# A change to a kernel

A Trainium2 kernel in raw Bass. Each change is traced through the code before it is run; then its result is given, and at the end why.

## The inputs

From the reference program:

~~~python
D_MODEL = 1024
BATCH = 1
SEQ = 256
DEPTH = 1
PLE_DIM = 256
BRANCH_WIDTH = D_MODEL // 2
N_BRANCH = 3
FOX_HEAD_DIM = 64
FOX_HEADS = BRANCH_WIDTH // FOX_HEAD_DIM
FOX_WIDTH = FOX_HEADS * FOX_HEAD_DIM
FOX_BLOCK = 128
SC_WIDTH = BRANCH_WIDTH
SC_KERNEL = 3
DN_HEAD_DIM = 128
DN_HEADS = BRANCH_WIDTH // DN_HEAD_DIM
DN_WIDTH = DN_HEADS * DN_HEAD_DIM
DN_CONV = 4
DN_CHUNK = 64
D_FF = 128 * ((8 * D_MODEL // 3 + 127) // 128)
FFN_CONV = 3
EPS = 1e-6
IN_SIZES = (3 * FOX_WIDTH, FOX_HEADS, 3 * SC_WIDTH, 3 * DN_WIDTH, DN_HEADS, DN_HEADS, DN_WIDTH, N_BRANCH * D_MODEL)
IN_WIDTH = sum(IN_SIZES)
DEPTH_2 = 2
CHUNK = 64
N_EVEN = (DEPTH_2 + 1) // 2
N_ODD = DEPTH_2 // 2
RMS_EPS = 1e-6
DIFF_HEADS = 4
DIFF_HEAD_DIM = 64
DIFF_V_DIM = 2 * DIFF_HEAD_DIM
DIFF_WIDTH = DIFF_HEADS * DIFF_V_DIM
Q_BLOCK = 128
POOL_WINDOWS = (2, 4, 8, 16)
POOL_GROUPS = len(POOL_WINDOWS)
POOL_WIDTH = D_MODEL // 2
POOL_GROUP_DIM = POOL_WIDTH // POOL_GROUPS
GLA_HEADS = 4
def setup_inputs(seed=0):
    out = dict(first_inputs(seed))
    for name, value in second_inputs(seed + 1).items():
        if name != "x":
            out[name + "_2"] = value
    return out
def setup_inputs(seed=0):
    import zlib
    import numpy as np
    out = dict(_drawn_inputs(seed))
    spreads = {}
    factors = {'fox_q_gain': 8.0,
     'fox_k_gain': 8.0,
     'dn_norm_gain': 6.541,
     'g_ffn': 3.455,
     'g_ple': 200.0,
     'norm_ffn_2': 2.971,
     'norm_final_2': 22.958,
     'ab_lambda_2': 5.118,
     'ab_subln_2': 31.518,
     'gla_b_gk_2': 3.81,
     'gla_norm_2': 200.0,
     'pool_scale_2': 6.47}
    for name, (base, spread) in spreads.items():
        noise = np.random.default_rng([zlib.crc32(name.encode()), seed]).standard_normal(out[name].shape)
        drawn = base * np.exp(spread * noise) if base else spread * noise
        out[name] = jnp.asarray(drawn.astype(out[name].dtype))
    for name, factor in factors.items():
        out[name] = (out[name] * factor).astype(out[name].dtype)
    return out
~~~

## The kernel

This version passes the check below. Parts that the changes do not touch are left out, as marked.

~~~python
import math
from contextlib import ExitStack
import concourse.bass as bass
from concourse import mybir
P = 128
ALU = mybir.AluOpType
ACT = mybir.ActivationFunctionType
AX = mybir.AxisListType
F32 = mybir.dt.float32
F32R = mybir.dt.float32r
# ... lines 11 to 16 stand in the diff
EPS = 1e-6
def build(nc, a):
    T, D = a["x"].shape[1:]
    TT = T // P
    KD = D // P
    FH, FD = a["b_fox_f"].shape[1], a["fox_q_gain"].shape[1]
    FW = FH * FD
    SW = a["sc_conv_w"].shape[2]
    DH, DV = a["dn_a_log"].shape[1], a["dn_norm_gain"].shape[1]
    DW = DH * DV
    NB = a["w_branch"].shape[1]
    BT = SW // P
    DFF = a["w_down"].shape[1]
    UPT = DFF // P
    PLE = a["w_ple"].shape[1]
    CH = 64
    NCH = T // CH
    LI = 0.8 - 0.6 * math.exp(0.0)
    GK = a["gla_w_gk_up_2"].shape[2]
    GR = a["gla_w_gk_up_2"].shape[1]
    GH, GV = a["gla_norm_2"].shape[1:]
    DFF2 = a["ffn_w2_2"].shape[1]
    POOLS = (2, 4, 8, 16)
    w_in = a["w_in"][0]
    o_fox, o_f = 0, 3 * FW
    o_sc = o_f + FH
    o_dn = o_sc + 3 * SW
    o_b = o_dn + 3 * DW
    o_a = o_b + DH
# ... lines 46 to 52 left out
    def add(kind, src, act, needs, groups, **more):
        free = [(g, taken[g]) for g in groups if more.get("first", True)]
        units.append(dict(kind=kind, src=src, act=act, needs=needs, free=free, **more))
# ... lines 56 to 60 left out
        before = [u for u in units if u["kind"] in "CB"]
        bank = 5 if before and before[-1]["kind"] == "C" and before[-1]["bank"] == 4 else 4
# ... lines 63 to 84 left out
    def last_product(u, add_, i):
# ... lines 86 to 99 left out
        else:
            turning[u] = (i, [after("g0"), ("x_half", 1 + sum(r[1][0] != "x_half" and r[1][1][0] == "x_half"
# ... lines 102 to 104 left out
        step("norm", i, 0)
        step(add_, u, 2)
        for pair in range(1, 4):
            step("norm", i, pair)
# ... lines 109 to 114 left out
    def weave(fill, mixed):
        pending = []
        halves_ = [(u, part, then) for u, *then in fill for part in range(2)]
        scale, credit, done = len(halves_) / sum(n for n, _ in mixed), 0.0, 0
# ... lines 119 to 171 left out
        bank, groups = (4, ["c4", "c5"]) if n < NB - 1 else (2 * g, [f"g{g}"])
# ... lines 173 to 354 left out
    def squared_relu_part(i, norm):
        n, rows_of = DFF2 // 256, {}
        for c in range(n + 1):
            if c < n:
                u = unit_c(a["ffn_w1_2"][i], 256 * c, "h", [("norm_lo", (norm + 1) * KD)])
# ... lines 360 to 374 left out
        last_product(rows_of[n - 1], "resid", norm + 1)
# ... lines 376 to 421 left out
    with ctx:
        def sb(name, shape, dt=F32):
            return ctx.enter_context(nc.sbuf_tensor(name, shape, dt))
        sems = {}
        def sem(name):
            if name not in sems:
                sems[name] = ctx.enter_context(nc.semaphore(name))
            return sems[name]
        with nc.sbuf_tensor("raw", [P, RAW, UNIT], F32) as raw:
            pass
        wlo = sb("low", [P, RAW, UNIT], F32R)
        whi = sb("whi", [P, SPLIT, UNIT], F32R)
# ... lines 434 to 436 left out
        with nc.sbuf_tensor("zhead", [P, 2 * BT, T], F32), nc.sbuf_tensor("zT", [P, BT, T], F32) as zT:
# ... lines 438 to 441 left out
        ps = ctx.enter_context(nc.psum_tensor("ps", [P, 8, 512], F32))
# ... lines 443 to 510 left out
        S = by(xs[:, 1, 0:512], DH)
# ... lines 512 to 549 left out
        def param(name, src, block, n):
            at = sum(k for b, _, k in sources if b == block)
            place[name] = (block, at)
            sources.append((block, src, n))
# ... lines 554 to 556 left out
        param("norm_ffn", as_rows(a["norm_ffn_2"], "i (k p) -> (i k) p"), 0, 2 * KD)
        param("gla_norm", as_rows(a["gla_norm_2"][0], "h (k p) -> (h k) p"), 0, KD)
        param("fox_gain", [a["fox_q_gain"], a["fox_k_gain"]], 0, 2)
        param("dn_gain", a["dn_norm_gain"], 0, 1)
        param("subln", a["ab_subln_2"], 0, 1)
        param("pool_scale", as_rows(a["pool_scale_2"][0], "(k p) -> k p"), 0, 4)
        param("sc_conv", as_rows(a["sc_conv_w"][0], "j (k p) -> (j k) p"), 0, 3 * BT)
        param("dn_conv", as_rows(a["dn_conv_w"][0], "j (k p) -> (j k) p"), 1, 4 * 3 * BT)
        for j in range(3):
            param(f"ffn_conv{j}", as_rows(a["ffn_conv_w"][0][j:j + 1], "j (k p) -> (j k) p"), (1, 2, 2)[j], 2 * UPT)
        def col(name, i):
            block, at = place[name]
            return colp[:, block, at + i:at + i + 1]
        def gain(i, k):
            return gcol0[:, k:k + 1] if i == 0 else col(gains[i][0], gains[i][1] + k)
        def cols(name, n, width):
            block, at = place[name]
            return colp[:, block, at:at + n].unsqueeze(2).to_broadcast([P, n, width])
        gains = [None, ("g_ffn", 0), ("g_ple", 0), ("norm_mix", 0), ("norm_ffn", 0),
                 ("norm_mix", KD), ("norm_ffn", KD)]
        n_rows, n_par = len(sources) + 3, 5
        groups = [(1, (2 * g, 2 * g + 1)) for g in range(4)] + [(0, tuple(range(4 * g, 4 * g + 4))) for g in range(2)]
        def turned(which, g):
            b, maps = groups[g]
            w = P * (b + 1)
            if which == 0:
                return [(i * w + kt * P, f, kt) for i, f in enumerate(maps) for kt in range(b + 1)]
            return [(i * w + kt * P, f // 2, kt) for i, f in enumerate(maps) if f % 2 == 0 for kt in range(b + 1)]
        att = [dict(q=fT[:, 0:4, :], k=fT[:, 4:8, :], S=S2, PT=PT2), dict(q=qkf[:, 0:4, :], k=qkf[:, 4:8, :], S=S2b, PT=PT2b)]
# ... lines 586 to 591 stand in the diff
        @block.sync
        def _(sp):
            for t in range(TT):
                sp.dma_start(x[:, t, :], a["x"][0][t * P:(t + 1) * P, :]).then_inc(sem(f"x_in{t}"), 16)
            for u in range(NU):
                if u >= RAW:
# ... lines 598 to 603 stand in the diff
                sp.dma_start(a["out"][0][t * P:(t + 1) * P, :], xs[:, t, :]).then_inc(sem("stored"), 16)
            sp.wait_ge(sem("stored"), 16 * TT)
        grow_bank, beta_bank, kk_banks = (6, 2), (7, 3), ((0, 1), (6, 7))
        made = {}
        single = [s[0] for s in order if s[0] in ("norm_first", "params", "dn_square", "dn_cum", "ple_p", "pool_mm")]
        single = {name: 1 + at for at, name in enumerate(single)}
        loaded = {"gmix": 16, "ple": 32, "pool": 64, "gla": 96, "nfin": 112}
        @block.gpsimd
        def _(pool):
            n = [0]
            def then(ins):
                n[0] += 1
                ins.then_inc(sem("constants"), 1)
                pool.wait_ge(sem("constants"), n[0])
            then(pool.memset(ident[:, :], 0.0))
            then(pool.affine_select(out=ident[:, :], in_=ident[:, :], compare_op=ALU.not_equal, fill=1.0,
                                    base=0, pattern=[[-1, P]], channel_multiplier=1))
            then(pool.memset(warm[:, :], 0.0))
            then(pool.memset(eps[:, :], EPS))
            made["ident"] = n[0]
            then(pool.memset(rows[:, :, :], 0.0))
            at = {}
            for b, src, k in sources:
                r = at.get(b, 0)
                if isinstance(src, list):
                    for i, j in ((0, 0), (0, 1), (1, 0), (1, 1)):
                        pool.dma_start(rows[r + i:r + i + 1, b, FD * j:FD * (j + 1)], src[i])\
                           .then_inc(sem("rows_in"), 16)
                else:
                    pool.dma_start(rows[r:r + k, b, :], src).then_inc(sem("rows_in"), 16)
# ... lines 634 to 664 left out
            src, sums = pu, (p1, p2, p3, p4)
            def chained(ins):
                n[0] += 1
                ins.then_inc(sem("constants"), 1)
                pool.wait_ge(sem("constants"), n[0])
            chained(pool.memset(pu[:, :, 0:W0], 0.0))
            for l, dst in enumerate(sums):
                s = 1 << l
                at = 2 * s - 1
                chained(pool.tensor_tensor(dst[:, l:4, at:E_], src[:, l:4, at:E_], src[:, l:4, at - s:E_ - s], ALU.add))
                src = dst
            for g, w in enumerate(POOLS):
                pool.tensor_tensor(pfix[:, g, :], sums[g][:, g, W0:W0 + 16], inv[:, g, :], ALU.mult)
                chained(pool.tensor_scalar(pr[:, g, 16:T], sums[g][:, g, W0 + 16:E_], 1.0 / w, None, ALU.mult))
            pool.tensor_tensor(pr[:, :, 16:T], pr[:, :, 16:T], pu[:, :, W0 + 16:E_], ALU.subtract)
            pool.tensor_tensor(pr[:, :, 0:16], pfix, pu[:, :, W0:W0 + 16], ALU.subtract).then_inc(sem("pool_r"), 1)
        @block.scalar
        def _(act):
            n = [0]
            def link(ins):
                n[0] += 1
                ins.then_inc(sem("act_own"), 1)
                act.wait_ge(sem("act_own"), n[0])
            roots = [0]
            def root(ap, scale):
                roots[0] += 1
                act.wait_ge(sem("root_in"), roots[0])
                act.activation(ap, ap, ACT.Sqrt, scale=scale, bias=eps[:, :]).then_inc(sem("root_out"), 1)
            def square_sums(parts_):
# ... lines 694 to 699 stand in the diff
                    act.wait_ge(sem("unit_done"), u - SPLIT + 1)
                act.activation(whi[:, u % SPLIT, :], raw[:, u % RAW, :], ACT.Copy).then_inc(sem("hi_done"), 1)
            def load_params(j):
                if j == 1:
                    act.dma_start(wsm[0][:, :, FH:NSM], rows_by_tile(w_in, 0, D, o_b, 2 * DH))\
                       .then_inc(sem("params_in"), 16)
                    return
                act.dma_start(bias16[:, 0:FH], a["b_fox_f"][0].partition_broadcast(P)).then_inc(sem("params_in"), 16)
                act.dma_start(bias16[:, FH + DH:NSM], a["dn_dt_bias"][0].partition_broadcast(P))\
                   .then_inc(sem("params_in"), 16)
                act.dma_start(alog[:, :], a["dn_a_log"][0].partition_broadcast(P)).then_inc(sem("params_in"), 16)
                act.dma_start(wsm[0][:, :, 0:FH], rows_by_tile(w_in, 0, D, o_f, FH)).then_inc(sem("params_in"), 16)
            def norm_first(waits):
                link(act.activation(warm[:, :], warm[:, :], ACT.Sqrt))
                for t in range(TT):
                    act.wait_ge(sem(waits[t][0]), waits[t][1])
# ... lines 716 to 726 stand in the diff
                    act.activation(hhi[:, k, :], ps[:, turn_banks[i][pair], (k % 2) * T:(k % 2 + 1) * T], ACT.Copy,
                                   scale=gain(i, k)).then_inc(sem("norm_hi"), 1)
            def norm_sum(i, ready):
                for t in range(TT):
                    act.wait_ge(sem(ready[2 * t][0]), ready[2 * t][1])
                    square_sums([(xs[:, t, :], x[:, t, :], ss[:, t, 0:1])])
                if i in (4, 6):
                    act.activation(rs[:, :], ss[:, :, 0], ACT.Copy, scale=1.0 / D, bias=EPS)\
                       .then_inc(sem("root_out"), 1)
                else:
                    act.activation(rs[:, :], ss[:, :, 0], ACT.Sqrt, scale=1.0 / D, bias=eps[:, :])\
                       .then_inc(sem("root_out"), 1)
                if i == 4:
                    act.dma_start(bgk, a["gla_b_gk_2"]).then_inc(sem("act_load"), 16)
                    act.dma_start(wgu, a["gla_w_gk_up_2"][0]).then_inc(sem("act_load"), 16)
            def params():
                act.wait_ge(sem("constants"), made["all"])
                act.wait_ge(sem("colp_done"), 3)
            def small_split():
                act.wait_ge(sem("params_in"), 16 * n_par)
                act.activation(smhi[:, 0:cut], smraw, ACT.Copy).then_inc(sem("small_hi"), 1)
            def small():
                act.wait_ge(sem("small_done"), 1)
                act.activation(smT, ps[0:NSM, 6, 0:T], ACT.Copy).then_inc(sem("small_exp"), 1)
            def small_turn():
                act.wait_ge(sem("small_abs"), 1)
                act.activation(zz[:, 1], zz[:, 1], ACT.Exp, scale=-1.0).then_inc(sem("small_exp"), 1)
                act.activation(alog[:, :], alog[:, :], ACT.Exp).then_inc(sem("small_exp"), 1)
                act.wait_ge(sem("small_exp"), 3)
# ... lines 756 to 758 left out
            def fox_qkv(j, u, freed):
                act.wait_ge(sem("unit_done"), u + 1)
                g = j % 2
                for t in range(TT):
                    ins = act.activation(fqkv[:, t, 512 * j:512 * (j + 1)], ps[:, 2 * g + t, :], ACT.Copy)
                ins.then_inc(sem(f"g{g}"), 1)
            def sc(e, part, j, u):
                act.wait_ge(sem("unit_done"), u + 1)
                out = cy[:, e % 2, :, :]
                if part == 1:
                    act.activation(out, tiles(ps[:, units[u]["bank"], :]), ACT.Copy).then_inc(took(u)[0], 1)
                if part == 0:
                    act.wait_ge(*took(u))
                    act.activation(ahi[:, BT + 2 * e:BT + 2 * e + 2, :], out, ACT.Copy).then_inc(sem("sc_hi"), 1)
            def conv_copy(j, u):
# ... lines 774 to 776 left out
                act.activation(conv[:, j % 2, :, PAD:PAD + T], tiles(ps[:, units[u]["bank"], :]), ACT.Copy)\
# ... lines 778 to 780 left out
            def fox_turn(t):
                for b in range(2):
                    act.wait_ge(sem("fox_turned"), 2 * t + b + 1)
                    act.activation(fT[:, 4 * b:4 * b + 4, t * P:(t + 1) * P], by(ps[:, 2 * t + b, :], 4), ACT.Copy,
                                   scale=col("fox_gain", b)).then_inc(sem("fox_T"), 1)
            def fox_cum(t):
                for b in range(2):
                    act.wait_ge(sem("fox_cummed"), 2 * t + b + 1)
                    act.activation(fbias[:, 4 * b:4 * b + 4, t * P:(t + 1) * P], by(ps[:, 2 * t + b, :], 4), ACT.Copy,
# ... lines 790 to 799 left out
            def att_turn(w, g):
# ... lines 801 to 804 left out
                act.activation(att[w]["PT"][:, g % 2, 0:k], ps[:, 6 + g % 2, 0:k], ACT.Copy)\
                   .then_inc(sem(f"att{w}_PT"), 1)
            def fox_out():
                act.wait_ge(sem("att0_used"), 6)
                for b in range(2):
                    act.activation(ahi[:, 2 * b:2 * b + 2, :], tiles(ps[:, b, :]), ACT.Copy)\
# ... lines 811 to 813 left out
                act.activation(zT[:, 2 * e:2 * e + 2, :], tiles(ps[:, units[u]["bank"], :]), ACT.Silu)\
# ... lines 815 to 817 left out
                act.activation(gates[:, 2 * e:2 * e + 2, :], tiles(ps[:, units[u]["bank"], :]), ACT.Sigmoid)\
# ... lines 819 to 827 left out
            def dn_x0(t):
                act.wait_ge(sem("dn_x0_turned"), t + 1)
                act.activation(X[t], by(ps[:, 2 * t, :], DH), ACT.Copy).then_inc(sem("dn_X"), 1)
            def dn_y(t, l):
                act.wait_ge(sem("dn_BX"), 2 * (l - 1) + t + 1)
                act.activation(Y[t], by(ps[:, 7 - t, :], DH), ACT.Copy).then_inc(sem("dn_Y"), 1)
            def dn_sol(t):
                act.wait_ge(sem("dn_solved"), 2 * t + 2)
                act.activation(kcT[:, :, t * P:(t + 1) * P], by(ps[:, 7, :], DH), ACT.Copy)\
                   .then_inc(sem("dn_kcT"), 1)
            def head_sums(t, src, width, junk, floors=None):
                n_h = src.shape[1]
                square_sums([(junk[:, h, :], src[:, h, :], ss[:, t, h:h + 1]) for h in range(n_h)])
                r_ = ss[:, t, 0:n_h]
                if floors is None:
# ... lines 843 to 851 left out
            def dn_out(t):
                act.wait_ge(sem("dn_y2"), t + 1)
                act.activation(ahi[:, 2 * BT:3 * BT, t * P:(t + 1) * P], XT[0], ACT.Copy).then_inc(sem("dn_hi"), 1)
            def merge(n_, g, b, u):
                if n_ == NB - 1:
                    s = slice(4 * g + 2 * b, 4 * g + 2 * b + 2)
                    act.wait_ge(sem("merged"), 2 * g + b + 1)
                    act.activation(hhi[:, s, :], mg[:, s, :], ACT.Copy).then_inc(sem("merged_hi"), 1)
            def glu(c, down):
# ... lines 861 to 863 left out
                if down is not None:
                    act.wait_ge(sem("unit_done"), down + 1)
                s = 2 * (c % 2)
                act.activation(ahi[:, s:s + 2, :], cy[:, 1, :, :], ACT.Copy).then_inc(sem("glu_hi"), 1)
# ... lines 868 to 877 left out
            def ple_p():
                act.wait_ge(sem("params_in"), 16 * n_par + 16)
                act.activation(smhi[:, cut:SMALL], lowraw, ACT.Copy).then_inc(sem("small_hi"), 1)
                act.wait_ge(sem("pe_single"), single["ple_p"])
                act.activation(ahi[:, 4:6, :], tiles(ps[:, 6, :]), ACT.Copy).then_inc(sem("ple_hi"), 1)
# ... lines 883 to 887 left out
            def ab_v(u):
                act.wait_ge(sem("norm_rs"), 3)
                act.wait_ge(sem("unit_done"), u + 1)
                for t in range(TT):
                    ins = act.activation(vtok[:, t, :], ps[:, t, :], ACT.Copy, scale=rs[:, t:t + 1])
# ... lines 893 to 896 left out
            def pool_mm():
                act.wait_ge(sem("pool_y"), 1)
                act.activation(ahi[:, 4:8, :], pr, ACT.Copy).then_inc(sem("pool_hi"), 1)
# ... lines 900 to 902 left out
            def ab_turn(b):
                act.wait_ge(sem("ab_oturned"), b + 1)
                act.activation(ahi[:, 0:4, b * P:(b + 1) * P], by(ps[:, 6 + b, :], 4), ACT.Copy,
# ... lines 906 to 910 left out
                act.activation(cy[:, i % 2, :, :], tiles(ps[:, units[u]["bank"], :]), ACT.Relu)\
                   .then_inc(took(u)[0], 1)
            def relu2_split(i, c, down):
                act.wait_ge(sem("relu2_sq"), i + 1)
                if down is not None:
                    act.wait_ge(sem("unit_done"), down + 1)
                s = 2 * (c % 2)
                act.activation(ahi[:, s:s + 2, :], cy[:, i % 2, :, :], ACT.Copy).then_inc(sem("relu2_hi"), 1)
# ... lines 919 to 923 left out
            def gla_cum():
                for b in range(2):
                    act.wait_ge(sem("gla_cummed"), b + 1)
                    act.activation(bcum[:, 2 * b:2 * b + 2, :], tiles(ps[:, 6 + b, :]), ACT.Copy,
# ... lines 928 to 935 left out
            def gla_v(u):
                act.wait_ge(sem("norm_rs"), 5)
                for t in range(TT):
                    act.wait_ge(sem("half_done") if t == 0 else sem("unit_done"), u + 1)
                    act.activation(vg[:, t, :].rearrange("p (b n) -> p b n", b=2), ps[:, 2 * t:2 * t + 2, :],
                                   ACT.Copy, scale=rs[:, t:t + 1]).then_inc(sem(f"g{t}"), 1)
# ... lines 942 to 945 left out
            def gla_sum(t):
                act.wait_ge(sem("gla_o"), t + 1)
                src = ps[:, 2 * t:2 * t + 2, :].rearrange("p b (h d) -> p (b h) d", d=GV)
                head_sums(t, src, GV, gy[0].rearrange("p (h c) t -> p h (c t)", h=GH))
            def gla_turn(b):
                for t in range(TT):
                    act.wait_ge(sem("gla_y"), 2 * b + t + 1)
                    act.activation(ahi[:, 4 * b:4 * b + 4, t * P:(t + 1) * P], gy[t][:, 4 * b:4 * b + 4, :],
                                   ACT.Copy).then_inc(sem("gla_hi"), 1)
# ... lines 955 to 978 left out
                act.activation(dnr[:, 1], ps[:, 7, 8:16].rearrange("p (h t) -> p h t", t=TT), ACT.Sqrt, bias=eps[:, :])\
                   .then_inc(sem("root_out"), 1)
            fox_taken = [s[3] for s in order if s[0] == "fox_qkv"]
            parts = dict(norm=norm, norm_first=norm_first, norm_sum=norm_sum, params=params, small_split=small_split, small=small,
                         small_turn=small_turn, fox_qkv=fox_qkv, sc=sc, dn=dn, fox_turn=fox_turn,
                         load_params=load_params, glu=glu, relu2_split=relu2_split, ple_load=ple_load,
                         fox_cum=fox_cum, att_scores=att_scores, att_turn=att_turn, fox_out=fox_out, z=z,
                         gate=gate, dn_cum=dn_cum, dn_decay=dn_decay, dn_x0=dn_x0, dn_y=dn_y,
                         dn_sol=dn_sol, dn_out=dn_out, merge=merge, ple_gate=ple_gate, ple_p=ple_p,
                         ab_qk=ab_qk, ab_v=ab_v, lam=lam, pool_mm=pool_mm,
                         relu2=relu2, gla_gate=gla_gate, gla_cum=gla_cum,
                         gla_arg=gla_arg, gla_v=gla_v,
                         gla_g=gla_g, gla_sum=gla_sum, gla_turn=gla_turn, final=final, fox_norm=fox_norm,
                         dn_silu=dn_silu, dn_unit=dn_unit, dn_sum=dn_sum, ab_sum=ab_sum, ab_turn=ab_turn)
            parts["mm"] = lambda u, part: split_high(u + LEAD) if part == 0 and u + LEAD < NU else None
            act.dma_start(grow[:, :], a["g_mix"][0].rearrange("(k p) -> k p", p=P)).then_inc(sem("act_load"), 16)
            act.wait_ge(sem("constants"), made["ident"])
            for s in order:
                if s[0] in parts:
                    parts[s[0]](*s[1:])
        @block.vector
        def _(dve):
            n = [0]
            def link(ins):
                n[0] += 1
                ins.then_inc(sem("dve_own"), 1)
                dve.wait_ge(sem("dve_own"), n[0])
            def own(ins, name, value):
                ins.then_inc(sem(name), 1)
# ... lines 1008 to 1015 stand in the diff
            def root(ap, ins=None):
                roots[0] += 1
                if ins is not None:
                    ins.then_inc(sem("root_in"), 1)
                dve.wait_ge(sem("root_out"), roots[0])
                link(dve.reciprocal(ap, ap))
            def norm_root(i, t):
                root(ss[:, t, 0:1])
                if i == 0:
                    dve.tensor_scalar(diag[:, t, :], ident[:, :], ss[:, t, 0:1], None, ALU.mult)\
                       .then_inc(sem("norm_diag"), 1)
                    return
                if t == 0:
                    dve.wait_ge(sem("act_load"), loaded["nfin"])
                dve.scalar_tensor_tensor(out=xs[:, t, :], in0=x[:, t, :], scalar=ss[:, t, 0:1], in1=nfin,
                                         op0=ALU.mult, op1=ALU.mult).then_inc(sem("final_x"), 1)
            def split_late(u):
                if u + LEAD < NU:
                    split_low(u + LEAD)
            def norm_first(waits):
# ... lines 1036 to 1048 stand in the diff
            def norm_sum(i, ready):
                roots[0] += 1
                dve.wait_ge(sem("root_out"), roots[0])
                own(dve.reciprocal(rs[:, :], rs[:, :]), "norm_rs", i)
                if i in (1, 3, 5):
                    for t in range(TT):
                        dve.tensor_scalar(diag[:, t, :], ident[:, :], rs[:, t:t + 1], None, ALU.mult)\
                           .then_inc(sem("norm_diag"), 1)
            def norm_wide(i):
                dve.wait_ge(sem("wide_made"), (i + 1) // 2)
                link(dve.tensor_copy(rwide[:, :], ps[:, 7, 0:T]))
            def scaled(out, u, scale=1.0):
                dve.wait_ge(sem("unit_done"), u + 1)
                own(dve.scalar_tensor_tensor(out=out, in0=tiles(ps[:, units[u]["bank"], :]), scalar=scale,
                                             in1=wide(rwide[:, :].unsqueeze(1), [2, T]), op0=ALU.mult,
                                             op1=ALU.mult), *took_name(u))
            def ab_qk(e, u):
                scaled(qkf[:, 2 * e:2 * e + 2, :], u, FD ** -0.5 if e < 2 else 1.0)
            def pool_u(e, u):
                scaled(pu[:, 2 * e:2 * e + 2, W0:W0 + T], u)
            def gla_low():
                dve.wait_ge(sem("gla_lowed"), 1)
                dve.tensor_tensor(gkT[0:GR, :], ps[0:GR, 6, 0:T], rwide[0:GR, :], ALU.mult).then_inc(sem("gla_gkT"), 1)
            def gla_qk(e, u):
                scaled(gqT[:, 2 * e:2 * e + 2, :], u, (GK // GH) ** -0.5 if e < GK // 256 else 1.0)
            def gla_g(e, u):
                scaled(sgT[:, 2 * e:2 * e + 2, :], u)
            def params():
                dve.wait_ge(sem("constants"), made["all"])
# ... lines 1078 to 1082 left out
            def small_split():
                dve.wait_ge(sem("small_hi"), 1)
                dve.tensor_tensor(smlo[:, 0:cut], smraw, smhi[:, 0:cut].bitcast(F32), ALU.subtract)\
                   .then_inc(sem("small_lo"), 1)
            def small_turn():
# ... lines 1088 to 1096 left out
                link(dve.scalar_tensor_tensor(out=zz[:, 1], in0=zz[:, 3], scalar=-1.0, in1=zz[:, 1],
                                              op0=ALU.add, op1=ALU.subtract))
                link(dve.reciprocal(zz[:, 3], zz[:, 3]))
                link(dve.tensor_tensor(zz[:, 1], zz[:, 1], zz[:, 3], ALU.mult))
                link(dve.tensor_tensor(zz[:, 2], zz[:, 2], zz[:, 1], ALU.subtract))
# ... lines 1102 to 1106 left out
                own(dve.scalar_tensor_tensor(out=zz[:, 3], in0=zz[:, 0], scalar=0.0, in1=zz[:, 2],
                                             op0=ALU.min, op1=ALU.subtract), "small_lsg", 1)
# ... lines 1109 to 1112 left out
            def sc(e, part, j, u):
# ... lines 1114 to 1117 left out
                    own(dve.tensor_tensor(conv[:, j % 2, :, PAD:PAD + T], tiles(ps[:, units[u]["bank"], :]), out,
                                          ALU.mult), *took_name(u))
                    taps("sc_conv", 3, BT, 2 * e, j, out)
                if part == 0:
                    dve.wait_ge(sem("unit_done"), u + 1)
                    own(dve.tensor_tensor(out, tiles(ps[:, units[u]["bank"], :]), out, ALU.mult), *took_name(u))
                    dve.wait_ge(sem("sc_hi"), e + 1)
                    s = slice(BT + 2 * e, BT + 2 * e + 2)
                    dve.tensor_tensor(alo[:, s, :], out, ahi[:, s, :].bitcast(F32), ALU.subtract)\
# ... lines 1127 to 1130 left out
            def taps(name, width, per_tap, tile0, j, out):
                for i in range(width - 1, -1, -1):
                    lag = width - 1 - i
                    for q in range(2):
                        src = conv[:, j % 2, q, PAD - lag:PAD - lag + T]
                        w = col(name, i * per_tap + tile0 + q)
                        if lag == 0:
                            ins = dve.tensor_scalar(out[:, q, :], src, w, None, ALU.mult)
                        else:
                            ins = dve.scalar_tensor_tensor(out=out[:, q, :], in0=src, scalar=w,
# ... lines 1141 to 1144 left out
            def taps_ffn(tile0, j, out):
                for i in range(2, -1, -1):
                    for q in range(2):
                        src = conv[:, j % 2, q, PAD - 2 + i:PAD - 2 + i + T]
                        w = col(f"ffn_conv{i}", tile0 + q)
                        if i == 2:
                            ins = dve.tensor_scalar(out[:, q, :], src, w, None, ALU.mult)
                        else:
                            ins = dve.scalar_tensor_tensor(out=out[:, q, :], in0=src, scalar=w,
# ... lines 1154 to 1169 left out
            def att_scores(w, g):
# ... lines 1171 to 1179 left out
                if w == 0:
                    dve.wait_ge(sem("fox_bias"), 4)
                    for odd, (dst, src) in enumerate(halves_):
                        link(dve.tensor_tensor(dst, src, fbias[:, maps[0] + odd:maps[0] + k:2, 0:width], ALU.add))
                    link(dve.tensor_tensor(Sg[:, :, diag], Sg[:, :, diag], wide(cneg[:, :].unsqueeze(1), [k, P]),
                                           ALU.add))
                else:
                    for dst, src in halves_:
                        if b:
                            link(dve.tensor_copy(dst[:, :, 0:P], src[:, :, 0:P]))
                        link(dve.tensor_tensor(dst[:, :, diag], src[:, :, diag],
# ... lines 1191 to 1193 left out
            def att_norm(w, g):
# ... lines 1195 to 1197 left out
                exps = sum(len(m) for _, m in groups[:g + 1])
# ... lines 1199 to 1213 left out
            def fox_out():
                for b in range(2):
                    dve.wait_ge(sem("fox_hi"), b + 1)
                    s = slice(2 * b, 2 * b + 2)
                    dve.tensor_tensor(alo[:, s, :], tiles(ps[:, b, :]), ahi[:, s, :].bitcast(F32), ALU.subtract)\
# ... lines 1219 to 1228 left out
            def dn_cum():
# ... lines 1230 to 1233 left out
                dve.tensor_tensor(gx[:, :, 1, :], pg[:, :, 1, :], gcol[:, :, :], ALU.subtract)\
# ... lines 1235 to 1253 left out
            def dn_decay(t):
                dve.wait_ge(sem("dn_eg"), t + 1)
                link(dve.tensor_tensor(DT[t], by(ps[:, grow_bank[t], :], DH),
                                       wide(gcol[:, t, :].unsqueeze(2), [DH, P]), ALU.subtract))
# ... lines 1258 to 1268 left out
            def dn_x0(t):
                link(dve.tensor_tensor(Bl[t], LT[t], wide(lev[:, 0, :].unsqueeze(1), [DH, P]), ALU.mult))
                dve.tensor_tensor(XT[t], wide(ident[:, :].unsqueeze(1), [DH, P]), Bl[t], ALU.subtract)\
# ... lines 1272 to 1276 left out
            def dn_z(t, l):
                n_ = 2 * (l - 1) + t + 1
                dve.wait_ge(sem("dn_XBX"), 2 * n_)
                own(dve.tensor_tensor(XT[t], XT[t], by(ps[:, 2 * t, :], DH), ALU.subtract), "dn_X2", 2 * n_ - 1)
                own(dve.tensor_tensor(X[t], X[t], by(ps[:, 2 * t + 1, :], DH), ALU.subtract), "dn_X2", 2 * n_)
# ... lines 1282 to 1284 left out
            def dn_new(c):
# ... lines 1286 to 1290 left out
                own(dve.tensor_tensor(part, part, by(ps[p0:p0 + CH, 0, :], DH), ALU.subtract), "dn_vnew", c)
# ... lines 1292 to 1304 left out
            def head_scale(t, out, src, width):
                heads = src.shape[1]
                r_ = ss[:, t, 0:heads]
                root(r_)
                return dve.tensor_tensor(out, src, wide(r_.unsqueeze(2), [heads, width]), ALU.mult)
            def dn_sum(t):
                head_scale(t, rhsk[:, t], by(ps[:, 2 + t, :], DH), DV).then_inc(sem("dn_onorm"), 1)
            def dn_out(t):
# ... lines 1313 to 1320 left out
                own(dve.tensor_tensor(alo[s], XT[0], ahi[s].bitcast(F32), ALU.subtract), "dn_lo", t + 1)
# ... lines 1322 to 1328 left out
                ins = dve.tensor_tensor(gate_, tiles(ps[:, units[u]["bank"] + b, :]), gate_, ALU.mult)
# ... lines 1330 to 1342 left out
            def merge_lo(i):
                dve.wait_ge(sem("merged_hi"), i + 1)
                s = slice(2 * i, 2 * i + 2)
                dve.tensor_tensor(hlo[:, s, :], mg[:, s, :], hhi[:, s, :].bitcast(F32), ALU.subtract)\
# ... lines 1347 to 1369 left out
            def glu(c, down):
# ... lines 1371 to 1374 left out
                own(dve.tensor_tensor(alo[:, s, :], cy[:, 1, :, :], ahi[:, s, :].bitcast(F32), ALU.subtract),
                    "glu_lo", c + 1)
            def ple_p():
                dve.wait_ge(sem("small_hi"), 2)
                dve.tensor_tensor(smlo[:, cut:SMALL], lowraw, smhi[:, cut:SMALL].bitcast(F32), ALU.subtract)\
                   .then_inc(sem("small_lo"), 1)
                dve.wait_ge(sem("ple_hi"), 1)
                dve.tensor_tensor(alo[:, 4:6, :], tiles(ps[:, 6, :]), ahi[:, 4:6, :].bitcast(F32), ALU.subtract)\
# ... lines 1383 to 1398 left out
            def lam():
# ... lines 1400 to 1404 left out
                link(dve.tensor_tensor(lamw[:, 2:3], lamw[:, 1:2], lamw[:, 0:1], ALU.subtract))
                link(dve.tensor_scalar(lamw[:, 2:3], lamw[:, 2:3], -LI, None, ALU.add))
            def pool_mm():
# ... lines 1408 to 1413 left out
                dve.tensor_tensor(alo[:, 4:8, :], pr, ahi[:, 4:8, :].bitcast(F32), ALU.subtract)\
# ... lines 1415 to 1417 left out
            def ab_turn(b):
                dve.wait_ge(sem("ab_hi"), b + 1)
                s = (slice(None), slice(0, 4), slice(b * P, (b + 1) * P))
                dve.scalar_tensor_tensor(out=alo[s], in0=by(ps[:, 6 + b, :], 4), scalar=col("subln", 0),
                                         in1=ahi[s].bitcast(F32), op0=ALU.mult, op1=ALU.subtract)\
# ... lines 1423 to 1427 left out
            def relu2_split(i, c, down):
                dve.wait_ge(sem("relu2_hi"), i + 1)
                s = slice(2 * (c % 2), 2 * (c % 2) + 2)
                dve.tensor_tensor(alo[:, s, :], cy[:, i % 2, :, :], ahi[:, s, :].bitcast(F32), ALU.subtract)\
                   .then_inc(sem("relu2_lo"), 1)
            def gla_gate():
# ... lines 1434 to 1438 left out
                own(dve.tensor_tensor(gla, gmin, gla, ALU.subtract), "gla_la", 1)
            def gla_mask(l):
# ... lines 1441 to 1453 left out
                dst = attn if l == 0 else atmp
                own(dve.tensor_tensor(dst, two, wide(mask.unsqueeze(1), [TT * GH, P]), ALU.mult), "gla_took", l + 1)
# ... lines 1456 to 1459 left out
            def gla_arg(l):
# ... lines 1461 to 1465 left out
                if l == 7:
                    own(dve.tensor_tensor(E1[:, :, 0:P], wide(bcum[:, :, P - 1:P], [GH, P]), bcum[:, :, 0:P],
                                          ALU.subtract), "gla_arg", 8)
# ... lines 1469 to 1472 left out
                dve.tensor_tensor(e_[:, :, 1, :], b_[:, :, 1, :], ref, ALU.subtract)
                own(dve.tensor_tensor(e_[:, :, 0, :], ref, b_[:, :, 0, :], ALU.subtract), "gla_arg", l + 1)
# ... lines 1475 to 1483 left out
            def gla_turn(b):
# ... lines 1485 to 1491 left out
                                                       op0=ALU.mult, op1=ALU.mult)
                    own(ins, "gla_y", 2 * b + t + 1)
                for t in range(TT):
                    dve.wait_ge(sem("gla_hi"), 2 * b + t + 1)
                    s = (slice(None), slice(4 * b, 4 * b + 4), slice(t * P, (t + 1) * P))
                    own(dve.tensor_tensor(alo[s], gy[t][:, 4 * b:4 * b + 4, :], ahi[s].bitcast(F32), ALU.subtract),
                        "gla_lo", 2 * b + t + 1)
            gla_qk_ready = [took(s[2]) for s in order if s[0] == "gla_qk"][2:]
            parts = dict(norm=norm, norm_first=norm_first, norm_sum=norm_sum, norm_wide=norm_wide, ab_qk=ab_qk,
                         pool_u=pool_u, gla_low=gla_low, gla_qk=gla_qk, gla_g=gla_g,
                         params=params, small_turn=small_turn, sc=sc, dn=dn, fox_norm=fox_norm,
                         dn_sum=dn_sum, ab_sum=ab_sum, ab_turn=ab_turn, gla_sum=gla_sum, gla_turn=gla_turn,
                         att_scores=att_scores, att_norm=att_norm, glu=glu, relu2_split=relu2_split,
                         fox_out=fox_out, dn_unit=dn_unit, small_split=small_split, dn_cum=dn_cum, dn_tok=dn_tok,
                         dn_pre=dn_pre, dn_decay=dn_decay, dn_kk=dn_kk, dn_x0=dn_x0, dn_y=dn_y, dn_z=dn_z, dn_sol=dn_sol,
                         dn_new=dn_new, dn_state=dn_state, dn_out=dn_out, merge=merge, merge_lo=merge_lo, resid=resid, up=up,
                         ple_p=ple_p, ple_x=ple_x, lam=lam, pool_mm=pool_mm,
                         relu2=relu2, gla_gate=gla_gate, gla_mask=gla_mask, gla_mul=gla_mul,
                         gla_arg=gla_arg,
                         norm_root=norm_root, split_late=split_late)
            parts["mm"] = lambda u, part: split_low(u + LEAD) if part == 1 and u not in late and u + LEAD < NU else None
            dve.wait_ge(sem("constants"), made["ident"])
            for s in order:
                if s[0] in parts:
                    parts[s[0]](*s[1:])
        @block.tensor
        def _(pe):
            def mm(u, part):
# ... lines 1520 to 1526 stand in the diff
                else:
                    for name, v in w.get("needs_last", ()):
                        pe.wait_ge(sem(name), v)
                first = part == 0
                free = w["free"] if w["kind"] == "T" else w["free"][part:part + 1]
                for name, v in free:
                    if v:
                        pe.wait_ge(sem(name), v)
                hi, lo = (hhi, hlo) if w["act"] == "h" else (ahi, alo)
                k0 = w.get("k0", 0)
                def normed(k):
                    if (first or w["kind"] == "C") and u in fresh:
                        pe.wait_ge(sem("norm_lo"), KD * fresh[u] + k + 1)
                if w["kind"] in "CB":
                    nk, width = (KD, 256) if w["kind"] == "C" else (4, 512)
                    n = width // P // 2
                    if u in fresh:
                        out = by(ps[:, w["bank"], :], 2)
                        for k in range(4 * part, 4 * part + 4):
                            if k == 2:
                                norm_turn(fresh[u], 1, range(4, KD))
                            normed(k)
                            for ct in range(2):
                                at = k * width + ct * P
                                wh, wl = whi[:, s, at:at + P], low[:, at:at + P]
                                opens = k == 0 and ct == 0
                                pe.matmul(out[:, ct, :], wh, hi[:, k, :], start=opens, stop=False,
                                          skip_group_check=True)
                                pe.matmul(out[:, ct, :], wh, lo[:, k, :], start=False, stop=False,
                                          skip_group_check=True)
                                ins = pe.matmul(out[:, ct, :], wl, hi[:, k, :], start=False, stop=k == KD - 1,
                                                skip_group_check=True)
                        ins.then_inc(sem("half_done") if part == 0 else sem("unit_done"), 1)
                        return
                    for ct in range(part * n, part * n + n):
                        out = ps[:, w["bank"] + ct // 2, (ct % 2) * T:(ct % 2 + 1) * T]
                        for k in range(nk):
                            at = k * width + ct * P
                            wh, wl = whi[:, s, at:at + P], low[:, at:at + P]
                            normed(k)
                            pe.matmul(out, wh, hi[:, k0 + k, :], start=k == 0, stop=False)
                            pe.matmul(out, wh, lo[:, k0 + k, :], start=False, stop=False)
                            ins = pe.matmul(out, wl, hi[:, k0 + k, :], start=False, stop=k == nk - 1)
                else:
                    nk, banks = (4, [(w.get("bank", 0) + part, 0)]) if w["kind"] == "T" else \
                        (2, [(2 * part + b, b) for b in range(2)])
                    width = 512 if w["kind"] == "T" else D
                    for bank, b in banks:
                        out = ps[:, bank, :]
                        for k in range(nk):
                            at = k * width + 512 * b
                            wh, wl = whi[:, s, at:at + 512], low[:, at:at + 512]
# ... lines 1579 to 1584 stand in the diff
                            pe.matmul(out, xh, wl, start=False, stop=False)
                            ins = pe.matmul(out, xl, wh, start=False, stop=stop)
                        if u in turning and part == 1 and b == 0:
                            ins.then_inc(sem("late_half"), 1)
                            norm_turn(turning[u][0], 0, range(KD))
                            norm_turn(turning[u][0], 1, range(4))
                ins.then_inc(sem("half_done") if part == 0 else sem("unit_done"), 1)
                if part == 0 and u in fresh and w["kind"] == "D":
                    norm_turn(fresh[u], 1, range(4, KD))
            def norm_turn(i, t, ks):
                pe.wait_ge(sem(turned_by[i][t + ks[0] // 4][0]), turned_by[i][t + ks[0] // 4][1])
                for k in ks:
                    at = (k % 2) * T + t * P
                    ins = pe.transpose(ps[:, turn_banks[i][k // 2], at:at + P], x[:, t, k * P:(k + 1) * P], ident[:, :])
                    if t == TT - 1 and k % 2:
                        ins.then_inc(sem("norm_turned"), 1)
            def norm_wide(i):
                pe.wait_ge(sem("norm_diag"), TT + TT * ((i + 1) // 2))
                for t in range(TT):
                    ins = pe.matmul(ps[:, 7, t * P:(t + 1) * P], ones[:, :], diag[:, t, :], start=True, stop=True)
                ins.then_inc(sem("wide_made"), 1)
            def norm_first(waits):
                pe.wait_ge(sem("act_load"), loaded["gmix"])
                pe.transpose(ps[:, 0, 0:KD], grow[:, :], ident[0:KD, 0:KD]).then_inc(sem("pe_single"), 1)
                for t in range(TT):
                    pe.wait_ge(sem("norm_diag"), t + 1)
                    for k in range(KD):
                        at = (k % 2) * T + t * P
                        ins = pe.matmul(ps[:, turn_banks[0][k // 2], at:at + P], x[:, t, k * P:(k + 1) * P], diag[:, t, :],
# ... lines 1614 to 1622 left out
                pe.wait_ge(sem("norm_lo"), KD)
# ... lines 1624 to 1825 left out
                pe.wait_ge(sem("norm_lo"), 6 * KD)
# ... lines 1827 to 1915 left out
def kernel(**inputs):
# ... lines 1917 to 1922 left out
    for name in _INS:
        v = _np.ascontiguousarray(inputs[name])
        arrays[f"in_{name}"] = v
        args[name] = nc.dram_tensor(f"in_{name}", v.shape, _mybir.dt.from_np(v.dtype), kind="ExternalInput").ap()
    shape = inputs["x"].shape
    args["out"] = nc.dram_tensor("out_0", shape, _mybir.dt.from_np(_np.dtype("float32")), kind="ExternalOutput").ap()
# ... lines 1929 to 1931 left out
~~~

## The check

Each version is built for the chip and then run in the instruction-level simulator with its race detector on. The run must end, and the outputs must be finite and agree with the reference within bounds. A version can fail by a data race, a semaphore race, a deadlock, NaN or inf, wrong values, a read of memory that it has not written, or a refusal by the build. The simulator fills memory that was never written with NaN and refuses most reads of bytes that still belong to an earlier tile. The race detector takes semaphore waits and drains, with what follows from them, as order. Queue order serves between TensorE's matmuls and transposes, except in the row-tile case below; on another engine it does not order a compute instruction's write after an earlier compute instruction's read, whatever the distance. It also counts as data races, when nothing orders them, two engines on one PSUM bank and 32-partition quadrant, reads included; two matmuls from different row tiles of one tiling mode into one bank and quadrant; and two Pool instructions in which different Q7 cores both read or both write the same 16 partitions, the cores being counted from each operand's start partition. A wait on an engine's compute instruction covers its earlier compute instructions. Most reads of SBUF or PSUM bytes last written under another tensor's name are refused, padding included.

## Change 1, to the kernel above

~~~diff
--- before.py
+++ after.py
@@ -11,6 +11,7 @@
 UNIT = 2048
 RAW = 5
 SPLIT = 3
+PIECES = (4, 2)
 LEAD = 2
 PAD = 4
 BIG = 1.0e30
@@ -586,6 +587,14 @@
         def took(u):
             g, n = units[u]["free"][0]
             return sem(g), n + 1
+        def piece_in(u, j):
+            return f"raw_in{u}" if j == PIECES[u] - 1 else f"piece_in{u}{j}"
+        def piece(ap, u, j):
+            n = UNIT // PIECES[u]
+            return ap[:, j * n:(j + 1) * n]
+        def splits(u, j=None):
+            return sum(PIECES[:u]) + (j + 1 if j is not None else PIECES[u]) if u < len(PIECES) else \
+                sum(PIECES) + u + 1 - len(PIECES)
         for name in ("params_in", "constants", "unit_done", "hi_done", "lo_done"):
             sem(name)
         block = ctx.enter_context(nc.Block())
@@ -598,6 +607,12 @@
                     sp.wait_ge(sem("unit_done"), u - RAW + 1)
                 src = units[u]["src"]
                 dst = raw[:, u % RAW, :].rearrange("p (k n) -> p k n", k=src.shape[1])
+                if u < len(PIECES):
+                    rows_ = src.shape[1] // PIECES[u]
+                    for j in range(PIECES[u]):
+                        sp.dma_start(dst[:, j * rows_:(j + 1) * rows_, :], src[:, j * rows_:(j + 1) * rows_, :])\
+                          .then_inc(sem(piece_in(u, j)), 16)
+                    continue
                 sp.dma_start(dst, src).then_inc(sem(f"raw_in{u % RAW}"), 16)
             for t in range(TT):
                 sp.wait_ge(sem("final_x"), t + 1)
@@ -694,6 +709,10 @@
                 for junk, src, total in parts_:
                     ins = act.activation(junk, src, ACT.Square, accum_out=total)
                 link(ins)
+            def high_piece(u, j):
+                act.wait_ge(sem(piece_in(u, j)), 16)
+                act.activation(piece(whi[:, u % SPLIT, :], u, j), piece(raw[:, u % RAW, :], u, j), ACT.Copy)\
+                   .then_inc(sem("hi_done"), 1)
             def split_high(u):
                 act.wait_ge(sem(f"raw_in{u % RAW}"), 16 * (u // RAW + 1))
                 if u >= SPLIT:
@@ -716,11 +735,17 @@
                     square_sums([(xs[:, t, :], x[:, t, :], ss[:, t, 0:1])])
                     act.activation(ss[:, t, 0:1], ss[:, t, 0:1], ACT.Sqrt, scale=1.0 / D, bias=eps[:, :])\
                        .then_inc(sem("root_out"), 1)
-                split_high(0)
+                high_piece(0, 0)
+                high_piece(0, 1)
                 act.wait_ge(sem("gcol0_done"), 1)
-                for pair in range(KD // 2):
-                    norm(0, pair)
-                split_high(1)
+                norm(0, 0)
+                high_piece(0, 2)
+                norm(0, 1)
+                high_piece(0, 3)
+                norm(0, 2)
+                norm(0, 3)
+                high_piece(1, 0)
+                high_piece(1, 1)
             def norm(i, pair):
                 act.wait_ge(sem("norm_turned"), KD // 2 * i + pair + 1)
                 for k in (2 * pair, 2 * pair + 1):
@@ -1008,8 +1033,13 @@
                 dve.wait_ge(sem(name), value)
             def wide(ap, shape):
                 return ap.to_broadcast([P] + shape)
+            def low_piece(u, j):
+                dve.wait_ge(sem("hi_done"), splits(u, j))
+                dve.tensor_tensor(piece(wlo[:, u % RAW, :], u, j), piece(raw[:, u % RAW, :], u, j),
+                                  piece(whi[:, u % SPLIT, :], u, j).bitcast(F32), ALU.subtract)\
+                   .then_inc(sem("lo_done"), 1)
             def split_low(u):
-                dve.wait_ge(sem("hi_done"), u + 1)
+                dve.wait_ge(sem("hi_done"), splits(u))
                 dve.tensor_tensor(wlo[:, u % RAW, :], raw[:, u % RAW, :], whi[:, u % SPLIT, :].bitcast(F32),
                                   ALU.subtract).then_inc(sem("lo_done"), 1)
             roots = [0]
@@ -1036,13 +1066,19 @@
                 dve.wait_ge(sem("pe_single"), single["norm_first"])
                 dve.tensor_copy(gcol0[:, :], ps[:, 0, 0:KD]).then_inc(sem("gcol0_done"), 1)
                 dve.wait_ge(sem("gcol0_done"), 1)
-                split_low(0)
-                for pair in range(KD // 2):
-                    norm(0, pair)
-                split_low(1)
+                low_piece(0, 0)
+                low_piece(0, 1)
+                norm(0, 0)
+                low_piece(0, 2)
+                norm(0, 1)
+                low_piece(0, 3)
+                norm(0, 2)
+                norm(0, 3)
+                low_piece(1, 0)
+                low_piece(1, 1)
             def norm(i, pair):
-                dve.wait_ge(sem("norm_hi"), KD * i + 2 * pair + 2)
                 for k in (2 * pair, 2 * pair + 1):
+                    dve.wait_ge(sem("norm_hi"), KD * i + 2 * pair + 2 if i else k + 1)
                     dve.scalar_tensor_tensor(out=hlo[:, k, :], in0=ps[:, turn_banks[i][pair], (k % 2) * T:(k % 2 + 1) * T],
                                              scalar=gain(i, k), in1=hhi[:, k, :].bitcast(F32),
                                              op0=ALU.mult, op1=ALU.subtract).then_inc(sem("norm_lo"), 1)
@@ -1520,7 +1556,8 @@
                 w = units[u]
                 s, low = u % SPLIT, wlo[:, u % RAW, :]
                 if part == 0:
-                    pe.wait_ge(sem("lo_done"), u + 1)
+                    if u >= len(PIECES):
+                        pe.wait_ge(sem("lo_done"), splits(u))
                     if u not in fresh:
                         for name, v in w["needs"]:
                             pe.wait_ge(sem(name), v)
@@ -1579,6 +1616,8 @@
                             xh = hi[:, k0 + k, part * P:(part + 1) * P]
                             xl = lo[:, k0 + k, part * P:(part + 1) * P]
                             start, stop = w["first"] and k == 0, w["last"] and k == nk - 1
+                            if u < len(PIECES) and part == 0 and k % (nk // PIECES[u]) == 0:
+                                pe.wait_ge(sem("lo_done"), splits(u, k // (nk // PIECES[u])))
                             if b == 0:
                                 normed(k0 + k)
                             pe.matmul(out, xh, wh, start=start, stop=False)
~~~

### Trace

1. The diff in order.
- `PIECES = (4, 2)` is a new constant.
- `piece_in`, `piece` and `splits` are new: semaphore names, column slices of a 2048-wide unit, and counts for `hi_done` and `lo_done`.
- SP: units 0 and 1 load in 4 and 2 DMAs into `raw[:, 0]` and `raw[:, 1]`, each with its own semaphore.
- ACT: `high_piece` is added, and `norm_first` interleaves pieces with `norm(0, pair)`.
- DVE: `low_piece` is added, `split_low` waits on `splits(u)`, and `norm_first` is interleaved.
- DVE `norm`: the `norm_hi` wait moves into the k loop and becomes `k + 1` for i = 0. It touches `hhi`, `hlo` and the PSUM banks `turn_banks[0]`.
- PE `mm`: the `lo_done` wait is skipped at entry for u < 2, and a wait per k is added in the branch for kinds other than C and B.

2. Semaphore names and DMA counts. Unit 0 gives `piece_in00`, `piece_in01`, `piece_in02`, `raw_in0`. Unit 1 gives `piece_in10`, `raw_in1`. Each is raised by 16 once by these loads.
Could the later wait of unit 5, `wait_ge(raw_in0, 16 * (5 // 5 + 1))` = 32, be met wrongly? `raw_in0` gets 16 from piece 3 of unit 0 and 16 from unit 5, so 32 needs both. Unit 6 on `raw_in1` counts likewise. Unit 5 is loaded only after `unit_done` >= 1. No two DMAs in flight share a semaphore here, so the Trainium skill's warning about a shared count does not bite.

3. Shapes of the pieces. With `src.shape[1]` = 4 and UNIT 2048, n is 512. Unit 0 has `rows_` = 1, so piece j is dst row j, columns 512j to 512j+511. Unit 1 has `rows_` = 2, with pieces of 1024 columns. `piece(...)` cuts the same columns: 2048/4 = 512 and 2048/2 = 1024. DMA writes, ACT reads and DVE reads agree. The lines that build the first two units are left out. Width 512 with `nk` 4 matches the T branch, which `fox_qkv` reads as 512 columns in each of two banks.

4. Counts of `splits`. `splits(0, 0..3)` = 1, 2, 3, 4. `splits(1, 0)` = 5, `splits(1, 1)` = 6, `splits(1)` = 6. `splits(2)` = 6 + 2 + 1 - 2 = 7, `splits(3)` = 8.
ACT raises `hi_done` in the order (0,0), (0,1), (0,2), (0,3), (1,0), (1,1), then `split_high(2)`: totals 1 to 7. DVE raises `lo_done` in the same order. Each wait names exactly its producer, and each count has one incrementing engine. The counts close.

5. Can the interleaving deadlock? ACT: pieces (0,0) and (0,1) need only DMA. Then comes `gcol0_done`, which DVE raises after `pe_single` and before any piece. ACT `norm(0, 0)` needs `norm_turned`, from PE, which needs `norm_diag` from DVE, issued earlier in `norm_root` as before. DVE `low_piece(0, 2)` needs `hi_done` 3, which ACT gives after its `norm(0, 0)`; that ACT norm waits on nothing DVE does later than the `gcol0` copy. `low_piece(0, 3)` and the unit 1 pieces follow the same pattern. No printed cycle exists.

6. PE waits. For u = 0, part 0, `nk // PIECES[0]` = 1, so k = 0, 1, 2, 3 wait for 1, 2, 3, 4. For u = 1, `4 // 2` = 2, so k = 0 waits for 5 and k = 2 for 6. At k = 2 the slice starts at column 1024, the start of piece 1. k = 1 covers 512 to 1023, inside piece 0. Part 1 follows on the same queue after the waits of part 0. Each `lo_done` also implies `hi_done` for `whi`, since DVE waited for it. This closes for T units.

7. Reuse of `whi`. Units 0, 1, 2 take slots 0, 1, 2; unit 3 waits for `unit_done` 1 in `split_high`. The pieces of units 0 and 1 write fresh slots. F32R outputs and F32 inputs are the same kinds as in the full-unit activation, in SBUF, legal for ACT and DVE.

8. The `norm` wait. ACT issues, for pair 0 after one `norm_turned` wait:
`act.activation(hhi[:, k, :], ps[:, turn_banks[i][pair], (k % 2) * T:(k % 2 + 1) * T] ...` for k = 0 and then k = 1, each with `norm_hi` +1. DVE reads the same source, `in0=ps[:, turn_banks[i][pair], ...]`.
The old wait for pair 0 was 2, so both ACT reads of the bank were complete before DVE's first read. The new waits are 1 for k = 0 and 2 for k = 1.
Does the data dependency hold? Yes: `hhi[:, 0]` is complete at `norm_hi` 1.

9. Is the bank kept apart, though? T = 256 fp32 columns, so k = 0 takes bytes 0 to 1023 and k = 1 takes bytes 1024 to 2047 of one 2 KiB bank, on all 128 partitions. At `norm_hi` = 1, DVE starts reading columns 0 to 255 while ACT's k = 1 activation reads columns 256 to 511 of that bank. ACT waits for nothing from DVE between its two activations, and DVE's k = 0 read does not wait for `norm_hi` 2. Neither access precedes the other by any chain.
The Trainium skill's PSUM page says two different engines on one bank and 32-partition quadrant collide, ScalarE read with VectorE read included, even at disjoint columns. The check counts that too.

10. Other pairs. Pair 1: DVE k = 2 waits for 3, while ACT's k = 3 read raises 4; pair 3: DVE k = 6 waits for 7, ACT k = 7 raises 8. Do the inserted waits help? `low_piece(0, 2)` waits for `hi_done` 3, which is after ACT's k = 1, but it stands after DVE `norm(0, 0)`, so it orders nothing for the k = 0 read. Before `norm(0, 0)` DVE has only waited for `hi_done` 2, which precedes ACT's norm. For pair 1, `hi_done` 3 precedes ACT's k = 2. The overlap is open in every pair.
For i > 0 the wait is still `KD * i + 2 * pair + 2`, as before.

11. Weighing. The loads, counts, slices and PE waits close on printed lines. The relaxed `norm_hi` wait leaves an ACT read and a DVE read of one PSUM bank unordered, four times in the first norm and already at its first pair. The missing order is in the program itself, so it does not depend on a schedule. Values would look right, as both engines only read; the forecast is a reported PSUM bank conflict between ACT k = 1 and DVE k = 0.

Verdict before the run: it fails with a data race (chance of passing: 4 in 100).

### Result

The version failed with a data race.

~~~text
PsumBankConflict: PSUM bank conflict (core 0): DVE READ(ps) and the earlier Activation READ(ps) both use PSUM bank 4, partitions 0-31, and nothing orders them: the earlier instruction is Activation instruction #10 and engine DVE is only synchronized with Activation instructions through #9.
Prior Instruction I-606 : ACT Activation out=[dt.float32r@hhi_set+256:[[2048, 128], [1, 256]]] in=[dt.float32@ps_set+2304:[[4096, 128], [1, 256]], 0, dt.float32@gcol0_set+1:[[8, 128], [1, 1]], 0] func=ActivationFunctionType.Copy  update:S[norm_hi]++1
Current Instruction I-1882 : DVE TensorScalarPtr wait:S[norm_hi]>=1 out=[dt.float32r@hlo_set:[[2048, 128], [1, 256]]] in=[dt.float32@ps_set+2048:[[4096, 128], [1, 256]], dt.float32@gcol0_set:[[8, 128], [1, 1]], dt.float32@hhi_set:[[2048, 128], [1, 256]]] op0=AluOpType.mult reverse0=False op1=AluOpType.subtract reverse1=False apply_transpose=False is_tensor_scalar_addr=False is_scalar_tensor_tensor=True is_tensor_tensor_scan=False negate_second_output=False  update:S[norm_lo]++1
~~~

## Trying a fix

Steps 8 to 10 found this fault: the message's DVE read, waiting for `norm_hi` >= 1, is the k = 0 subtraction, and Activation instruction #10 is the k = 1 copy, both on PSUM bank 4. The wait must count both copies of the pair again; the pieces can stay.

~~~diff
--- before.py
+++ after.py
@@ -1078,6 +1078,6 @@
                 low_piece(1, 1)
             def norm(i, pair):
+                dve.wait_ge(sem("norm_hi"), KD * i + 2 * pair + 2)
                 for k in (2 * pair, 2 * pair + 1):
-                    dve.wait_ge(sem("norm_hi"), KD * i + 2 * pair + 2 if i else k + 1)
                     dve.scalar_tensor_tensor(out=hlo[:, k, :], in0=ps[:, turn_banks[i][pair], (k % 2) * T:(k % 2 + 1) * T],
                                              scalar=gain(i, k), in1=hhi[:, k, :].bitcast(F32),
~~~

With the wait at `KD * i + 2 * pair + 2`, both ACT reads of a bank end before DVE's first read of it, in all four pairs, as in the passing kernel. The new wait adds no cycle: ACT issues both copies of a pair without waiting for DVE in between. What remains is a second fault behind the first, in the piecewise loads or in left-out lines that wait on `hi_done` or `lo_done`; steps 2 to 7 find the printed counts closed. Chance of passing: 88 in 100.

The patched version passed the check.

The run confirms that the wait for both copies, set before the k loop, clears the reported conflict and that no second fault shows in the check; the patched version was not run on a chip. The patch cures the fault. It gives up the overlap of DVE's first subtraction with ACT's second copy and keeps the pieces. "The wait must count both copies" is too strong: an ACT wait on `norm_lo` between its copies would also order them.

## Why change 1 failed

Two engines on one PSUM bank and 32-partition quadrant need an order between them, reads against reads and disjoint columns included; the rule stands in the check and in the Trainium skill's PSUM page. Before the change, the wait for the whole pair gave that order. A chip is exposed too: the skill page measured overlapping ScalarE and VectorE reads raising `PSUM_COLLISION` and mostly returning wrong data. This kernel on a chip: not run.

The trace in hindsight. The forecast of the trace was right. Steps 8 to 10 decided it and hold, and step 9 named the very pair reported. One sentence is false for a chip: step 11's "Values would look right, as both engines only read"; colliding reads there mostly return wrong data. Step 3 leaned on the left-out unit list for the T kind of units 0 and 1, and step 5 cleared deadlock on printed lines only. The patched version keeps the pieces, counts and PE waits, so its pass in the simulator settles those doubts there; a chip run is not shown. Of the four pairs in step 10, the message shows only the first.

To carry over. When a wait is loosened from a whole group to each item, check whether the producer's later items still access a PSUM bank and quadrant that the consumer's earlier items access, with nothing else to order the two, since ScalarE and VectorE reads alone conflict even on disjoint columns.
